# A change to a kernel

A Trainium2 kernel in Tile. Each change is traced through the code before it is run; then its result is given, and at the end why.

## The inputs

From the reference program:

~~~python
D_MODEL = 1024
BATCH = 1
SEQ = 1024
DEPTH = 1
DEC_BATCH = 8
DEC_SEQ = 16
PAST_LEN = 512
CHUNK = 64
MIX_WIDTH = D_MODEL
DN_WIDTH = MIX_WIDTH // 2
DN_HEADS = 4
DN_HEAD_DIM = DN_WIDTH // DN_HEADS
CONV_WIDTH = 4
CONV_CH = 3 * DN_WIDTH
POOL_WIDTH = MIX_WIDTH - DN_WIDTH
POOL_WINDOWS = (2, 4, 8, 16)
POOL_GROUPS = len(POOL_WINDOWS)
POOL_GROUP_DIM = POOL_WIDTH // POOL_GROUPS
POOL_HIST = max(POOL_WINDOWS) - 1
D_FF = 2816
N_IN = 4 * DN_WIDTH + 2 * DN_HEADS + POOL_WIDTH
EPS = 1e-6
kernel_name = "hybrid_deltanet_pool_macaron_step"
_drawn_inputs = setup_inputs
def setup_inputs(seed: int = 0) -> dict:
    key = jax.random.key(seed)
    ks = jax.random.split(key, 24)
    f32 = jnp.float32
    nrm = lambda k, shape, s: jax.random.normal(k, shape, f32) * s
    dt = jnp.exp(jax.random.uniform(ks[10], (DEPTH, DN_HEADS), f32, np.log(1e-3), np.log(1e-1)))
    return {
        "x_prompt": nrm(ks[0], (BATCH, SEQ, D_MODEL), 1.0),
        "x_sample": nrm(ks[1], (DEC_BATCH, DEC_SEQ, D_MODEL), 1.0),
        "state_delta": nrm(ks[2], (DEPTH, DEC_BATCH, DN_HEADS, DN_HEAD_DIM, DN_HEAD_DIM), 0.05),
        "state_conv": nrm(ks[3], (DEPTH, DEC_BATCH, CONV_WIDTH - 1, CONV_CH), 1.0),
        "state_pool": nrm(ks[4], (DEPTH, DEC_BATCH, POOL_HIST, POOL_WIDTH), 1.0),
        "norm_ffn1": 1.0 + nrm(ks[5], (DEPTH, D_MODEL), 0.02),
        "w_ffn1_gate": nrm(ks[6], (DEPTH, D_MODEL, D_FF), D_MODEL ** -0.5),
        "w_ffn1_up": nrm(ks[7], (DEPTH, D_MODEL, D_FF), D_MODEL ** -0.5),
        "w_ffn1_down": nrm(ks[8], (DEPTH, D_FF, D_MODEL), D_FF ** -0.5),
        "norm_mix": 1.0 + nrm(ks[9], (DEPTH, D_MODEL), 0.02),
        "w_in": nrm(ks[11], (DEPTH, D_MODEL, N_IN), D_MODEL ** -0.5),
        "conv_w": nrm(ks[12], (DEPTH, CONV_WIDTH, CONV_CH), CONV_WIDTH ** -0.5),
        "a_log": jnp.log(jax.random.uniform(ks[13], (DEPTH, DN_HEADS), f32, 1.0, 16.0)),
        "dt_bias": dt + jnp.log(-jnp.expm1(-dt)),
        "o_norm": 1.0 + nrm(ks[14], (DEPTH, DN_HEAD_DIM), 0.02),
        "w_pool": nrm(ks[15], (DEPTH, POOL_GROUPS, POOL_GROUP_DIM, POOL_GROUP_DIM), POOL_GROUP_DIM ** -0.5),
        "pool_scale": 1.0 + nrm(ks[16], (DEPTH, POOL_WIDTH), 0.02),
        "w_out": nrm(ks[17], (DEPTH, MIX_WIDTH, D_MODEL), MIX_WIDTH ** -0.5),
        "norm_ffn2": 1.0 + nrm(ks[18], (DEPTH, D_MODEL), 0.02),
        "w_ffn2_gate": nrm(ks[19], (DEPTH, D_MODEL, D_FF), D_MODEL ** -0.5),
        "w_ffn2_up": nrm(ks[20], (DEPTH, D_MODEL, D_FF), D_MODEL ** -0.5),
        "w_ffn2_down": nrm(ks[21], (DEPTH, D_FF, D_MODEL), D_FF ** -0.5),
        "norm_final": 1.0 + nrm(ks[22], (D_MODEL,), 0.02),
    }
def setup_inputs(seed=0):
    import zlib
    import numpy as np
    out = dict(_drawn_inputs(seed))
    spreads = {}
    factors = {'norm_ffn1': 4.562,
     'o_norm': 8.0,
     'pool_scale': 5.667,
     'norm_ffn2': 8.0,
     'norm_final': 2.812}
    for name, (base, spread) in spreads.items():
        noise = np.random.default_rng([zlib.crc32(name.encode()), seed]).standard_normal(out[name].shape)
        drawn = base * np.exp(spread * noise) if base else spread * noise
        out[name] = __import__('jax').numpy.asarray(drawn.astype(out[name].dtype))
    for name, factor in factors.items():
        out[name] = (out[name] * factor).astype(out[name].dtype)
    return out
~~~

## The kernel

This version passes the check below. Parts that the changes do not touch are left out, as marked.

~~~python
from contextlib import ExitStack
import concourse.bass as bass
import concourse.tile as tile
from concourse import mybir
from concourse._compat import with_exitstack
F32 = mybir.dt.float32
F32R = mybir.dt.float32r
AF = mybir.ActivationFunctionType
ALU = mybir.AluOpType
AX = mybir.AxisListType
P = 128
PRIO = 0
D = 1024
KT = D // P
DFF = 2816
NF = DFF // P
SEQ = 1024
NB, NS = 8, 16
TOK = SEQ + NB * NS
NH = 4
EPS = 1e-6
CHUNKS = [(0, 512), (512, 320), (832, 320)]
HIST = 15
WINS = (2, 4, 8, 16)
C_ID, C_TRI, C_STRIL, C_TRIS, C_STRILS, C_BLK, C_M16, C_M32, C_M64, C_NBLK, C_LOW, C_LOWS = [i * P for i in range(12)]
C_E16 = 12 * P
C_IND = C_E16 + 16
C_REC = C_IND + 8
C_END = C_REC + 64
@with_exitstack
def trunk(ctx: ExitStack, tc: tile.TileContext, xin, s0, convst, poolst, cm_in, vec_in, small_in,
# ... lines 32 to 34 left out
    V, A, G, T, SY = nc.vector, nc.scalar, nc.gpsimd, nc.tensor, nc.sync
    class Products:
        t = 0.0
        def put(self, r, time):
            self.t += time
        def matmul(self, out, lhs, rhs, **k):
            n = 1
            for d in out.shape[1:]:
                n *= d
            self.put(nc.tensor.matmul(out, lhs, rhs, **k),
                     n / 2400 + .003 if lhs.dtype == F32R else max(n, lhs.shape[-1]) / 600)
        def transpose(self, out, lhs, rhs):
            self.put(nc.tensor.transpose(out, lhs, rhs), out.shape[-1] / 1200)
    T = Products()
    const = ctx.enter_context(tc.tile_pool(name="const", bufs=1, side="left"))
    psum = ctx.enter_context(tc.tile_pool(name="psum", bufs=2, space=bass.MemoryType.PSUM))
    main = ctx.enter_context(tc.tile_pool(name="main", bufs=1, side="left"))
    uid = [0]
    def nm(s):
        uid[0] += 1
        return f"{s}_{uid[0]}"
    def pt(tag, shape=None):
        t = psum.tile([P, 512], F32, tag=tag, name=nm("ps_" + tag))
        return t
    vec = const.tile([P, 32 + 48 + 8 + 1], F32, tag="vec", name="vec")
    SY.dma_start(vec, vec_in)
    ident = const.tile([P, P], F32, tag="ident", name="ident")
    ones = const.tile([P, P], F32, tag="ones", name="ones")
    V.memset(ones, 1.0)
    epst = const.tile([P, 1], F32, tag="epst", name="epst")
# ... lines 65 to 67 left out
    SIZE = {f"A{i}": 2048 for i in range(7)} | {f"B{i}": 2560 for i in range(7)} | {f"R{i}": 1024 for i in range(4)}
    SIZE |= {"Q": 2048} | {f"O{i}": 1024 for i in range(7)}
    SIZE |= {f"x{c}{i}": KT // 2 * n for c, (_, n) in enumerate(CHUNKS) for i in range(2)}
    def region(tag, dt=F32):
        return main.tile([P, SIZE[tag]], dt, tag=tag, name=nm(tag))
    for tag in SIZE:
        region(tag)
    X = [None] * 3
    def x_new(c):
        X[c] = [region(f"x{c}{i}").rearrange("p (k n) -> p k n", k=KT // 2) for i in range(2)]
    def x_dma(c, dram, back=False):
        o, n = CHUNKS[c][0] * KT, KT // 2 * CHUNKS[c][1]
        for i in range(2):
            t, d = X[c][i].rearrange("p k n -> p (k n)"), dram[:, o + i * n:o + (i + 1) * n]
            SY.dma_start(d if back else t, t if back else d)
    def xk(c, k):
        return X[c][k // 4][:, k % 4, :]
    class Slots:
        def __init__(self):
            self.mem, self.n = {}, {}
        def place(self, t, *items):
            o = 0
            for tag, cols, bufs in items:
                for _ in range(bufs):
                    self.mem.setdefault(tag, []).append(t[:, o:o + cols])
                    o += cols
            assert o <= t.shape[-1], (o, items)
        def get(self, tag, *dims, slot=None):
            ring = self.mem[tag]
            if slot is None:
                slot = self.n.get(tag, 0)
                self.n[tag] = slot + 1
            size = 1
            for d in dims:
                size *= d
            t = ring[slot % len(ring)][:, :size]
            if len(dims) == 2:
                t = t.rearrange("p (a b) -> p a b", a=dims[0])
            if len(dims) == 3:
                t = t.rearrange("p (a b c) -> p a b c", a=dims[0], b=dims[1])
            return t
    W = {}
    pending = []
    def pace(ins):
        if pending:
            with tc.issue_after(ins):
                pending.pop(0)()
    def weights(raws, splits):
        W.update(raws=raws, splits=splits, i=0)
    def load_unit(src, e=None):
        i = W["i"]
        W["i"] += 1
        m = src.shape[-1]
        raw = region(W["raws"][i % len(W["raws"])])[:, :m]
        pace(SY.dma_start(raw, src).ins)
        hi, lo = [region(t, F32R)[:, :m] for t in W["splits"][i % len(W["splits"])]]
        A.copy(hi, raw)
        (e or V).tensor_sub(lo, raw, hi.bitcast(F32))
        return [t.rearrange("p (k c) -> p k c", c=P) for t in (hi, lo)]
    def load_mix(src, kind):
        with tc.high_priority(offset=300):
            return load_unit(src, G if kind in "o" else V)
    def mm3(out, whi, wlo, mhi, mlo, start, stop):
        T.matmul(out, whi, mhi, start=start, stop=False)
        T.matmul(out, whi, mlo, start=False, stop=False)
        T.matmul(out, wlo, mhi, start=False, stop=stop)
    def rstd_parts(c, tmp, r, fast=True):
        o, n = CHUNKS[c]
        acc = None
        for k in range(KT):
            s = tmp("nacc" if k == 0 else "nsq")[:, :n]
            A.activation(s, xk(c, k), AF.Square)
            if acc is None:
                acc = s
            else:
                V.tensor_add(acc, acc, s)
        if fast:
            yield
            yield from rstd_rest(n, acc, r)
        else:
            ss = pt("d")[:, :n]
            T.matmul(ss, ones, acc, start=True, stop=True)
            A.activation(r, ss, AF.Sqrt, bias=epst, scale=1.0 / D)
            V.reciprocal(r, r)
    def rstd_rest(n, acc, r):
        at = [min(i, n - P) for i in range(0, n, P)]
# ... lines 154 to 156 left out
        rt = const.tile([P, 4], F32, tag="rt", name=nm("rt"), bufs=3)[:, :len(at)]
# ... lines 158 to 163 left out
        A.copy(r, pr)
    def rstd_of(c, tmp, r, fast):
        for _ in rstd_parts(c, tmp, r, fast):
            pass
        return r
    def scale_split(c, wi, hi, lo):
        for k in range(KT):
            w = vec[:, wi * 8 + k:wi * 8 + k + 1]
            A.mul(hi[k], xk(c, k), w)
            V.scalar_tensor_tensor(lo[k], xk(c, k), w, hi[k].bitcast(F32), ALU.mult, ALU.subtract)
    def h_tiles(c):
        n = CHUNKS[c][1]
        t = [region(f"A{i}", F32R).rearrange("p (k n) -> p k n", n=n) for i in range(4)]
        return [[t[2 * j + k // 4][:, k % 4, :] for k in range(KT)] for j in range(2)]
    PAIRS = ((256, "A", (0, 0)), (320, "B", (1, 2)))
    STEPS = "B11 B21 T2 T1 T3 T4 B22".split()
    def halves(p):
        n, _, cs = PAIRS[p]
        return [[X[c][i][:, :, j * n:(j + 1) * n] if p == 0 else X[c][i] for i in range(2)] for j, c in enumerate(cs)]
    def operands(p, wi, RS):
        n, reg, cs = PAIRS[p]
        ns = Slots()
        op, turn = {}, [0]
        def split(name, src):
            t = region(f"{reg}{STEPS.index(name)}", F32R)[:, :8 * n].rearrange("p (s k n) -> p s k n", s=2, k=4)
            A.copy(t[:, 0], src)
            turn[0] += 1
            e = V if (name in ("B11", "T1") if RS else turn[0] % 2) else G
            e.tensor_sub(t[:, 1], src, t[:, 0].bitcast(F32))
            op[name] = [[t[:, s, k, :] for k in range(4)] for s in range(2)]
        def norm(c):
            m = CHUNKS[c][1]
            r = RS.get(c)
            if r is None:
                if not ns.mem:
                    ns.place(region(f"{reg}6"), ("nacc", 512, 1), ("nsq", 512, 2), ("r", 512, 1))
                r = ns.get("r", m)
                for _ in rstd_parts(c, lambda tag: ns.get(tag, 512), r):
                    yield op
            for k in range(KT):
                V.scalar_tensor_tensor(xk(c, k), xk(c, k), vec[:, wi * 8 + k:wi * 8 + k + 1], r, ALU.mult, ALU.mult)
                if k == 3:
                    yield op
            yield op
        (l1, l2), (r1, r2) = halves(p)
        for c in cs[:1 + p]:
            yield from norm(c)
        split("B11", l1)
        V.tensor_sub(l1, l1, r1)
        yield op
        split("T1", l1)
        yield op
        split("B21", l2)
        V.tensor_sub(r1, r2, r1)
        yield op
        split("B22", r2)
        yield op
        V.scalar_tensor_tensor(r2, l1, -1.0, r2, ALU.mult, ALU.subtract)
        split("T2", r2)
        yield op
        split("T3", r1)
        yield op
        V.scalar_tensor_tensor(l2, r2, -1.0, l2, ALU.mult, ALU.subtract)
        split("T4", l2)
        yield op
    def plain(f, units, cs, H, RS, fs, gk):
        g, u = units
        for c in cs:
            n = CHUNKS[c][1]
            pg, pu = pt("a")[:, :n], pt("b")[:, :n]
            for ps, (whi, wlo) in ((pg, g), (pu, u)):
                for k in range(KT):
                    mm3(ps, whi[:, k, :], wlo[:, k, :], H[c][0][k], H[c][1][k], k == 0, k == KT - 1)
            sg, su, go = fs.get("sg", n), fs.get("su", n), fs.get("go", 2, n)
            V.tensor_mul(sg, pg, RS[c])
            A.activation(sg, sg, AF.Silu)
            V.tensor_mul(su, pu, RS[c])
            V.tensor_mul(sg, sg, su)
            A.copy(go[:, 0], sg)
            G.tensor_sub(go[:, 1], sg, go[:, 0].bitcast(F32))
            SY.dma_start(gk[c][f].rearrange("p (s n) -> p s n", s=2), go.bitcast(F32))
    def gate_up(p, op, fs, wg, wu, gk, beside=lambda f: None):
        n, _, cs = PAIRS[p]
        gs = Slots()
        if p == 0:
            gs.place(region("x00"), ("p1", n, 2), ("c2", n, 2), ("c3", n, 2), ("sum", 512, 1))
            gs.place(region("x01", F32R), ("go", 4 * n, 2))
        else:
            gs.place(region("x10"), ("p1", n, 2), ("c2", n, 2))
            gs.place(region("x11"), ("c3", n, 2), ("sum", 512, 1))
            for i in range(2):
                gs.place(region(f"x2{i}", F32R), ("go", 4 * n, 1))
        for i in range(4):
            gs.place(region(f"R{i}"), ("raw", 1024, 1))
        gs.place(region("Q"), ("raw", 1024, 1), ("s", 512, 2))
        ring = [0]
        def piece(*src, more=None):
            t = region(f"O{ring[0] % 7}", F32R)
            ring[0] += 1
            hi, lo = t[:, :512], t[:, 512:]
            if len(src) == 2:
                t = gs.get("s", 512)
                G.tensor_add(t, *src)
                src = [t]
            src = src[0]
            if more:
                G.tensor_add(more[0], src, more[1])
            A.copy(hi, src)
            V.tensor_sub(lo, src, hi.bitcast(F32))
            return [x.rearrange("p (k c) -> p k c", k=4) for x in (hi, lo)]
        def product(ps, w, name, start=True, stop=True):
            (whi, wlo), (hhi, hlo) = w, op[name]
            for k in range(4):
                T.matmul(ps, whi[:, k, :], hhi[k], start=start and k == 0, stop=False, skip_group_check=True)
                T.matmul(ps, whi[:, k, :], hlo[k], start=False, stop=False, skip_group_check=True)
                T.matmul(ps, wlo[:, k, :], hhi[k], start=False, stop=stop and k == 3, skip_group_check=True)
        def load(f):
            raws = gs.get("raw", 1024), gs.get("raw", 1024)
            SY.dma_start(raws[0], wg[f])
            pace(SY.dma_start(raws[1], wu[f]).ins)
            return [r[:, i * 512:(i + 1) * 512] for r in raws for i in range(2)]
        def early(f):
            g1, g2, u1, u2 = w = load(f)
            be = pt("c")[:, :n]
            sm = gs.get("sum", 512)
            product(be, piece(u1, u2, more=(sm, g1)), "T1")
            c3 = gs.get("c3", n)
            A.mul(c3, be, -1.0)
            return w, c3, sm
        def keep(f, j, go, src):
            A.copy(go[:, 2 * j], src)
            G.tensor_sub(go[:, 2 * j + 1], src, go[:, 2 * j].bitcast(F32))
            d = gk[cs[j]][f].rearrange("p (s n) -> p s n", s=2)
            SY.dma_start(d[:, :, j * n:(j + 1) * n] if p == 0 else d, go[:, 2 * j:2 * j + 2].bitcast(F32))
        def tail(f, u2, al, p1, go):
            product(al, piece(u2), "T4", False, True)
            V.scalar_tensor_tensor(p1, al, -1.0, p1, ALU.mult, ALU.mult)
            keep(f, 0, go, p1)
        last = nxt = None
        for i, f in enumerate(fs):
            al, ga = pt("a")[:, :n], pt("b")[:, :n]
            p1, c2, go = gs.get("p1", n), gs.get("c2", n), gs.get("go", 4, n)
            if i == 0:
                nxt = early(f)
            (g1, g2, u1, u2), c3, sm = nxt
            product(al, piece(g1), "B11", True, True)
            A.copy(p1, al)
            product(ga, piece(g2), "B21")
            V.tensor_add(p1, p1, ga)
            A.activation(p1, p1, AF.Silu)
            if last:
                tail(*last)
            product(al, piece(sm), "T2", False, True)
            V.tensor_sub(c2, al, c3)
            de = pt("d")[:, :n]
            product(de, piece(sm, g2), "B22")
            V.tensor_add(c2, c2, de)
            A.activation(c2, c2, AF.Silu)
            if i + 1 < len(fs):
                nxt = early(fs[i + 1])
            product(al, piece(g1, u1), "T3", False, True)
            V.tensor_sub(c3, c3, al)
            G.tensor_mul(c2, c2, c3)
            keep(f, 1, go, c2)
            last = (f, u2, al, p1, go)
            beside(f)
        tail(*last)
    def down(c, wd, home, beside, done):
        n = CHUNKS[c][1]
        cuts = [(f0, min(8, NF - f0)) for f0 in range(0, NF, 8)]
        beside = iter(beside)
        groups = [(0, 1)] + [(d,) for d in range(2, KT)]
        for ds in groups:
            ps = {d: pt("d")[:, :n] for d in ds}
            for f0, m in cuts:
                for d in ds:
                    whi, wlo = load_unit(wd[d][:, f0 * P:(f0 + m) * P])
                    for i in range(m):
                        f = f0 + i
                        mm3(ps[d], whi[:, i, :], wlo[:, i, :], home[f][:, :n], home[f][:, n:], f == 0, f == NF - 1)
                    next(beside, None)
            for d in ds:
                V.scalar_tensor_tensor(xk(c, d), ps[d], 0.5, xk(c, d), ALU.mult, ALU.add)
                if done:
                    done(d)
        for _ in beside:
            pass
    SPLITS = (("O0", "O1"), ("O2", "O3"), ("O4", "O5"))
    def half_step(wi, wg, wu, gk, early):
        first = wi == 0
        src = xin if first else x_keep
        n, reg, cs = PAIRS[1]
        weights(("R0", "R1", "R2", "R3"), SPLITS)
        fs, ns = Slots(), Slots()
        rows = []
        for i in range(6):
            t = region(f"A{i}", F32R)
            rows += [t[:, j * n:(j + 1) * n] for j in range(6)]
        H = {c: [rows[16 * j + 8 * s:16 * j + 8 * s + 8] for s in range(2)] for j, c in enumerate(cs)}
        fs.place(region("x00"), ("sg", n, 2), ("su", n, 2))
        fs.place(region("x01", F32R), ("go", 2 * n, 2))
        ns.place(region("B6"), ("nacc", 512, 1), ("nsq", 512, 2))
        rq = region("Q")
        RS = {c: rq[:, j * 512:j * 512 + n] for j, c in enumerate(cs)}
        def norm(c):
            rstd_of(c, lambda tag: ns.get(tag, 512), RS[c], True)
        units = []
        for c, w in ((1, wg), (2, wu)):
            if first and c == 1:
                units.append(load_unit(w[0]))
            if first:
                x_new(c)
                x_dma(c, xin)
            scale_split(c, wi, *H[c])
            if not units or c == 2:
                units.append(load_unit(w[0]))
            if first and c == 1:
                SY.dma_start(ident, cm_in[:, :P])
            norm(c)
            if not first:
                x_dma(c, x_keep, True)
        for f in range(early):
            plain(f, units if f == 0 else (load_unit(wg[f]), load_unit(wu[f])), cs, H, RS, fs, gk)
        op = None
        for op in operands(1, wi, RS):
            pass
        nxt = [None, None]
        def beside(f):
            if f == early:
                x_new(0)
                x_dma(0, src)
            if f == early + 1:
                nxt[0] = operands(0, wi, {})
            if f > early:
                nxt[1] = next(nxt[0], nxt[1])
        gate_up(1, op, range(early, NF), wg, wu, gk, beside)
        for op in nxt[0]:
            nxt[1] = op
        fetch(1, gk, "B0", "B1", "B2", "B3", "B4", "B5")
        gate_up(0, nxt[1], range(NF), wg, wu, gk)
        rest()
    def downs(wd, gk, src, done=lambda c: None, after=lambda c: ()):
        weights(("R0", "R1", "O6"), SPLITS)
        x_new(1)
        fetch_x(1, src)
        fetch(0, gk, "B6", "x20", "x21", *[f"A{i}" for i in range(7)])
        x_new(0)
        fetch_x(0, src)
        down(1, wd, homes[1], (), done(1))
        rest()
        fetch(0, gk, "B0", "B1")
        rest()
        x_new(2)
        fetch(2, gk, "B2", "B3", "B4", "B5")
        fetch_x(2, src)
        down(0, wd, homes[0], after(1), done(0))
        rest()
        fetch(2, gk, "B6", "B0")
        rest()
        down(2, wd, homes[2], after(0), done(2))
        for _ in after(2):
            pass
        homes.clear()
    homes = {}
    def fetch(c, gk, *where):
        homes.setdefault(c, [])
        out = homes[c]
        n = 2 * CHUNKS[c][1]
        for tag in where:
            t = region(tag, F32R)
            for i in range(min(SIZE[tag] // n, NF - len(out))):
                f = len(out)
                out.append(t[:, i * n:(i + 1) * n])
                pending.append(lambda f=f: SY.dma_start(out[f].bitcast(F32), gk[c][f]))
    def fetch_x(c, dram):
        o, n = CHUNKS[c][0] * KT, KT // 2 * CHUNKS[c][1]
        for i in range(2):
            pending.append(lambda i=i: SY.dma_start(X[c][i].rearrange("p k n -> p (k n)"), dram[:, o + i * n:o + (i + 1) * n]))
    def rest():
        while pending:
            pending.pop(0)()
    half_step(0, wg1, wu1, g_keep, 4)
    downs(wd1, g_keep, xin)
    weights(("R0", "R1", "O6"), SPLITS)
    ms = Slots()
    mt = ms.get
    WIDE = HIST + 512 + NB * (HIST + NS)
    cm = region("Q")[:, :C_END]
    SY.dma_start(cm, cm_in)
    def cmat(c):
        return cm[:, c:c + P]
# ... lines 455 to 467 left out
    rb = mt("rstd", 640)
# ... lines 469 to 485 left out
    wab = const.tile([P, KT, 16], F32R, tag="wab", name="wab")
    A.copy(wab[:, :, 0:8], wabr)
    V.tensor_sub(wab[:, :, 8:16], wabr, wab[:, :, 0:8].bitcast(F32))
    S = [None] * NH
    free = [mt("S", P) for _ in range(5)]
    def ms_extra(t, n):
        return {tag: t[:, i * n:(i + 1) * n] for i, tag in enumerate(("k", "q", "gate"))}
    R = [mt("big", 512), rb[:, :320], rb[:, 320:]]
    ROWS = ((0, 1, 2, 0), (1, 0, 2, 1))
    def mix_block(blk, hb, extra, zrow):
# ... lines 496 to 498 left out
        H = [hb[c] for c in chunks]
        RS = R[0] if blk == 0 else rb
# ... lines 501 to 522 left out
            def col(i, w=4):
                return sc[:, i, :nu * 4].rearrange("p (u h) -> p u h", h=4)
            def bc(t):
                return t.unsqueeze(1).to_broadcast([P, nu, NH])
# ... lines 527 to 559 left out
        def project(w, evac):
            whi, wlo = w
            for i, ((o, n), (hi, lo)) in enumerate(zip(offs, H)):
                ps = pt("a")[:, :n]
                for k in range(KT):
                    mm3(ps, whi[:, k, :], wlo[:, k, :], hi[k], lo[k], k == 0, k == KT - 1)
                    if k % 4 == 4 - 1 and k < KT - 1:
                        yield 0
                with tc.high_priority(offset=PRIO):
                    evac(i, o, n, ps)
                yield 0
        def history(raw, hst, i, o, n, ps):
            m = min(o + n, 512) - o
            V.tensor_mul(raw[:, hst + o:hst + o + m], ps[:, :m], RS[:, o:o + m])
            if m < n:
                sv = raw[:, hst + 512:hst + 512 + NB * (hst + NS)].rearrange("p (b t) -> p b t", b=NB)
                V.tensor_mul(sv[:, :, hst:], ps[:, m:].rearrange("p (b t) -> p b t", b=NB),
                     RS[:, 512:640].rearrange("p (b t) -> p b t", b=NB))
# ... lines 578 to 602 left out
        def out_part(h, *parts):
            for j in range(2):
                w = load_mix(wout[2 * h + j], 'o')
                for (o, n), c in zip(offs, chunks):
                    for d in range(4):
                        po = pt("d")[:, :n]
                        for i, (hi, lo) in enumerate(parts):
                            mm3(po, w[0][:, 4 * i + d, :], w[1][:, 4 * i + d, :], hi[:, o:o + n], lo[:, o:o + n], i == 0, i == 1)
                        x = xk(c, 4 * j + d)
                        with tc.high_priority(offset=0):
                            V.tensor_add(x, x, po)
                        yield 0
        def oz_split(src, hi=None, lo=None, e=None):
            if hi is None:
                hi, lo = mt("ozh", 640), mt("ozl", 640)
            A.copy(hi[:, :nt], src)
            (e or V).tensor_sub(lo[:, :nt], src, hi[:, :nt].bitcast(F32))
            return hi, lo
        def p3(n):
            return pt("b")[:, :n * P].rearrange("p (u c) -> p u c", c=P)
        def get(tag, n, *dims):
            return mt(tag, 4, *dims)[:, :n] if n > 1 else mt(tag + "s", 1, *dims)
        def prework(h, q, k, v, samp):
# ... lines 626 to 644 left out
            DT = get("DT", n, P)
# ... lines 646 to 688 left out
        def inverse(pw):
# ... lines 690 to 704 left out
            def xrow(u, m):
                o = 16 * m if m < 8 else 128 + 8 * (m - 8) - 8
                return Xs[:, u, o + m + 1:o + 16]
# ... lines 708 to 717 left out
            U = pw["U"]
# ... lines 719 to 777 left out
            def finish():
                po = pt("c")[:, :P]
                T.transpose(po, osb, ident)
                gv = gate[:, pw["c0"] + u * P:pw["c0"] + (u + 1) * P]
                V.scalar_tensor_tensor(gv, gv, vec[:, 88:89], po, ALU.mult, ALU.mult)
# ... lines 783 to 866 left out
        def row_of(tag, h):
            row = 0 if tag == "v" else ROWS[blk][h]
            return extra[tag] if row == 2 else mt(tag, 640, slot=row)
        def proj(h):
            k = yield from conv_proj(1, h)
            q = yield from conv_proj(0, h)
            return k, q
        def gate_proj(h):
            gate = row_of("gate", h)
            wgt = load_mix(win[12 + h], 'g')
            yield from project(wgt, lambda i, o, n, ps: V.tensor_mul(gate[:, o:o + n], ps, RS[:, o:o + n]))
            A.activation(gate[:, :nt], gate[:, :nt], AF.Silu)
            return gate
# ... lines 880 to 915 left out
        def mapped(g, z, wpl):
            for o, n in offs:
                ps = pt("d")[:, :n]
                T.matmul(ps, wpl, z[:, o:o + n], start=True, stop=True)
                A.mul(z[:, o:o + n], ps, vec[:, 80 + g:81 + g])
# ... lines 921 to 969 left out
    def pair(acc, *sq):
        turn = [0]
        def get(tag):
            if tag == "nacc":
                return acc
            turn[0] += 1
            return sq[turn[0] % 2]
        return get
# ... lines 978 to 980 left out
    ahead = region("B4")
    z2 = ahead[:, 1536:]
    ahead = ms_extra(ahead, 512)
    blocks = {"A": mix_block(0, hb, ahead, lambda g: z2 if g % 2 == 0 else mt("z", WIDE))}
    def second():
        rows = []
        for tag in ("A0", "A1", "A2", "A3", "B4"):
            t = region(tag, F32R)
            rows += [t[:, i * 320:(i + 1) * 320] for i in range(SIZE[tag] // 320)]
        hb = {c: [rows[16 * (c - 1) + 8 * s:16 * (c - 1) + 8 * s + 8] for s in range(2)] for c in (1, 2)}
        for c in (1, 2):
            scale_split(c, 1, *hb[c])
        blocks["B"] = mix_block(1, hb, kept, lambda g: mt("z", WIDE))
        yield 1.5
    kept = {}
    def spill():
        x_dma(0, x_keep, True)
        kept.update(ms_extra(region("x00"), 640))
        xs = region("x01")
        ms.place(xs, ("S8", 1024, 1), ("kds", P, 2), ("vss", P, 2), ("ATs", P, 2), ("Us", P, 2))
        yield 0
    def task(name):
        b, w = name[0], name[1]
        if w == "H":
            return second()
        if w == "X":
            return spill()
        return blocks[b](w, int(name[2]))
    names = [b + w + str(h) for b in "AB" for w in "pvgmowycnx" for h in range(NH)] + ["Ad0", "Bd0", "Ar0", "BH0", "BX0"]
    names += ["B" + w + str(h) for w in "tzs" for h in range(NH)]
    after = {n: set() for n in names}
    def rule(n, *before):
        after[n].update(before)
    def prev(n, k=1):
        i = int(n[2]) - k
        return n[:2] + str(i) if i >= 0 else "A" + n[1] + str(i + NH) if n[0] == "B" and "A" + n[1] + "0" in after else None
# ... lines 1017 to 1053 left out
    assert not [n for n in fill if n not in names] and len(set(fill)) == len(fill)
    T.t = 0.0
    done, live = {}, {}
    cur = None
    left = list(urgent)
# ... lines 1059 to 1062 left out
        if cur is None and fill and all(i in done for i in after[fill[0]]):
# ... lines 1064 to 1093 left out
    half_step(2, wg2, wu2, g_keep, 4)
# ... lines 1095 to 1097 left out
    def square(c):
        def add(d):
            n = CHUNKS[c][1]
            t = nt.get("nsq" if d else "nacc", n)
            A.activation(t, xk(c, d), AF.Square)
            if d:
                V.tensor_add(squares[c], squares[c], t)
            else:
                squares[c] = t
        return add
# ... lines 1108 to 1141 left out
_OUTS = [("y", (P, KT * TOK)), ("pdelta", (NH, P, P)), ("pconv", (P, 36)), ("ppool", (P, 60)),
         ("sdelta", (NH, P, NB * P)), ("sconv", (P, 12 * NB * 3)), ("spool", (4, P, NB * HIST))]
def kernel(**inputs):
# ... lines 1145 to 1150 left out
    xin = np.concatenate([xT[:, :, o:o + n].transpose(1, 0, 2).reshape(P, KT * n) for o, n in CHUNKS], axis=1)
    def downs(w):
        return w.reshape(NF, P, KT, P).transpose(2, 1, 0, 3).reshape(KT, P, NF * P)
    def cols(w):
        return w.reshape(KT, P, -1, P).transpose(2, 1, 0, 3).reshape(-1, P, KT * P)
# ... lines 1156 to 1180 left out
    args = [nc.dram_tensor(k, v.shape, mybir.dt.from_np(v.dtype), kind="ExternalInput").ap() for k, v in arrays.items()]
    args += [nc.dram_tensor("out_" + k, s, F32, kind="ExternalOutput").ap() for k, s in _OUTS]
    args.append(nc.dram_tensor("x_keep", (P, KT * TOK), F32, kind="Internal").ap())
    args += [nc.dram_tensor(f"g_keep{c}", (NF, P, 2 * n), F32, kind="Internal").ap() for c, (_, n) in enumerate(CHUNKS)]
# ... lines 1185 to 1202 left out
~~~

## The check

Each version is built for the chip and then run in the instruction-level simulator with its race detector on. The run must end, and the outputs must be finite and agree with the reference within bounds. A version can fail by a data race, a semaphore race, a deadlock, NaN or inf, wrong values, a read of memory that it has not written, or a refusal by the build. The simulator fills memory that was never written with NaN and refuses most reads of bytes that still belong to an earlier tile. Tile gives a tile its slot at its first write; tiles of one tag take their slots in the order in which the code first writes them, while other ready work may be reordered; a deadlock over slots is found when the kernel is built. The race detector takes semaphore waits and drains, with what follows from them, as order. Queue order serves between TensorE's matmuls and transposes, except in the row-tile case below; on another engine it does not order a compute instruction's write after an earlier compute instruction's read, whatever the distance. It also counts as data races, when nothing orders them, two engines on one PSUM bank and 32-partition quadrant, reads included; two matmuls from different row tiles of one tiling mode into one bank and quadrant; and two Pool instructions in which different Q7 cores both read or both write the same 16 partitions, the cores being counted from each operand's start partition. A wait on an engine's compute instruction covers its earlier compute instructions. Most reads of SBUF or PSUM bytes last written under another tensor's name are refused, padding included.

## Change 1, to the kernel above

~~~diff
--- before.py
+++ after.py
@@ -108,25 +108,35 @@
             return t
     W = {}
     pending = []
-    def pace(ins):
-        if pending:
-            with tc.issue_after(ins):
+    def pace(ins, most=1):
+        with tc.issue_after(ins):
+            for _ in range(min(most, len(pending))):
                 pending.pop(0)()
     def weights(raws, splits):
         W.update(raws=raws, splits=splits, i=0)
-    def load_unit(src, e=None):
+    def load_unit(src, rows=None, e=None):
         i = W["i"]
         W["i"] += 1
-        m = src.shape[-1]
+        m = len(rows) * P if rows else src.shape[-1]
         raw = region(W["raws"][i % len(W["raws"])])[:, :m]
-        pace(SY.dma_start(raw, src).ins)
+        if rows:
+            o = 0
+            while o < len(rows):
+                n = 1
+                while o + n < len(rows) and rows[o + n] == rows[o] + n:
+                    n += 1
+                ins = SY.dma_start(raw[:, o * P:(o + n) * P], src[:, rows[o] * P:(rows[o] + n) * P]).ins
+                o += n
+        else:
+            ins = SY.dma_start(raw, src).ins
+        pace(ins)
         hi, lo = [region(t, F32R)[:, :m] for t in W["splits"][i % len(W["splits"])]]
         A.copy(hi, raw)
         (e or V).tensor_sub(lo, raw, hi.bitcast(F32))
         return [t.rearrange("p (k c) -> p k c", c=P) for t in (hi, lo)]
     def load_mix(src, kind):
         with tc.high_priority(offset=300):
-            return load_unit(src, G if kind in "o" else V)
+            return load_unit(src, None, G if kind in "o" else V)
     def mm3(out, whi, wlo, mhi, mlo, start, stop):
         T.matmul(out, whi, mhi, start=start, stop=False)
         T.matmul(out, whi, mlo, start=False, stop=False)
@@ -175,39 +185,28 @@
         n = CHUNKS[c][1]
         t = [region(f"A{i}", F32R).rearrange("p (k n) -> p k n", n=n) for i in range(4)]
         return [[t[2 * j + k // 4][:, k % 4, :] for k in range(KT)] for j in range(2)]
-    PAIRS = ((256, "A", (0, 0)), (320, "B", (1, 2)))
     STEPS = "B11 B21 T2 T1 T3 T4 B22".split()
-    def halves(p):
-        n, _, cs = PAIRS[p]
-        return [[X[c][i][:, :, j * n:(j + 1) * n] if p == 0 else X[c][i] for i in range(2)] for j, c in enumerate(cs)]
-    def operands(p, wi, RS):
-        n, reg, cs = PAIRS[p]
+    N = CHUNKS[1][1]
+    N0 = CHUNKS[0][1]
+    def operands(wi):
         ns = Slots()
+        ns.place(region("B6"), ("nacc", 512, 1), ("nsq", 512, 2), ("r", 512, 1))
         op, turn = {}, [0]
         def split(name, src):
-            t = region(f"{reg}{STEPS.index(name)}", F32R)[:, :8 * n].rearrange("p (s k n) -> p s k n", s=2, k=4)
+            t = region(f"B{STEPS.index(name)}", F32R)[:, :8 * N].rearrange("p (s k n) -> p s k n", s=2, k=4)
             A.copy(t[:, 0], src)
             turn[0] += 1
-            e = V if (name in ("B11", "T1") if RS else turn[0] % 2) else G
-            e.tensor_sub(t[:, 1], src, t[:, 0].bitcast(F32))
+            (V if turn[0] % 2 else G).tensor_sub(t[:, 1], src, t[:, 0].bitcast(F32))
             op[name] = [[t[:, s, k, :] for k in range(4)] for s in range(2)]
-        def norm(c):
-            m = CHUNKS[c][1]
-            r = RS.get(c)
-            if r is None:
-                if not ns.mem:
-                    ns.place(region(f"{reg}6"), ("nacc", 512, 1), ("nsq", 512, 2), ("r", 512, 1))
-                r = ns.get("r", m)
-                for _ in rstd_parts(c, lambda tag: ns.get(tag, 512), r):
-                    yield op
+        (l1, l2), (r1, r2) = X[1], X[2]
+        for c in (1, 2):
+            r = ns.get("r", N)
+            for _ in rstd_parts(c, lambda tag: ns.get(tag, 512), r):
+                yield op
             for k in range(KT):
                 V.scalar_tensor_tensor(xk(c, k), xk(c, k), vec[:, wi * 8 + k:wi * 8 + k + 1], r, ALU.mult, ALU.mult)
-                if k == 3:
+                if k % 4 == 3:
                     yield op
-            yield op
-        (l1, l2), (r1, r2) = halves(p)
-        for c in cs[:1 + p]:
-            yield from norm(c)
         split("B11", l1)
         V.tensor_sub(l1, l1, r1)
         yield op
@@ -226,37 +225,8 @@
         V.scalar_tensor_tensor(l2, r2, -1.0, l2, ALU.mult, ALU.subtract)
         split("T4", l2)
         yield op
-    def plain(f, units, cs, H, RS, fs, gk):
-        g, u = units
-        for c in cs:
-            n = CHUNKS[c][1]
-            pg, pu = pt("a")[:, :n], pt("b")[:, :n]
-            for ps, (whi, wlo) in ((pg, g), (pu, u)):
-                for k in range(KT):
-                    mm3(ps, whi[:, k, :], wlo[:, k, :], H[c][0][k], H[c][1][k], k == 0, k == KT - 1)
-            sg, su, go = fs.get("sg", n), fs.get("su", n), fs.get("go", 2, n)
-            V.tensor_mul(sg, pg, RS[c])
-            A.activation(sg, sg, AF.Silu)
-            V.tensor_mul(su, pu, RS[c])
-            V.tensor_mul(sg, sg, su)
-            A.copy(go[:, 0], sg)
-            G.tensor_sub(go[:, 1], sg, go[:, 0].bitcast(F32))
-            SY.dma_start(gk[c][f].rearrange("p (s n) -> p s n", s=2), go.bitcast(F32))
-    def gate_up(p, op, fs, wg, wu, gk, beside=lambda f: None):
-        n, _, cs = PAIRS[p]
-        gs = Slots()
-        if p == 0:
-            gs.place(region("x00"), ("p1", n, 2), ("c2", n, 2), ("c3", n, 2), ("sum", 512, 1))
-            gs.place(region("x01", F32R), ("go", 4 * n, 2))
-        else:
-            gs.place(region("x10"), ("p1", n, 2), ("c2", n, 2))
-            gs.place(region("x11"), ("c3", n, 2), ("sum", 512, 1))
-            for i in range(2):
-                gs.place(region(f"x2{i}", F32R), ("go", 4 * n, 1))
-        for i in range(4):
-            gs.place(region(f"R{i}"), ("raw", 1024, 1))
-        gs.place(region("Q"), ("raw", 1024, 1), ("s", 512, 2))
-        ring = [0]
+    def gate_up(wi, wg, wu, gk, H, RB, cs, ahead):
+        gs, ring = Slots(), [0]
         def piece(*src, more=None):
             t = region(f"O{ring[0] % 7}", F32R)
             ring[0] += 1
@@ -271,76 +241,137 @@
             A.copy(hi, src)
             V.tensor_sub(lo, src, hi.bitcast(F32))
             return [x.rearrange("p (k c) -> p k c", k=4) for x in (hi, lo)]
-        def product(ps, w, name, start=True, stop=True):
-            (whi, wlo), (hhi, hlo) = w, op[name]
+        def product(ps, w, hs, start=True, stop=True):
             for k in range(4):
+                (whi, wlo), (hhi, hlo) = w, hs
                 T.matmul(ps, whi[:, k, :], hhi[k], start=start and k == 0, stop=False, skip_group_check=True)
                 T.matmul(ps, whi[:, k, :], hlo[k], start=False, stop=False, skip_group_check=True)
                 T.matmul(ps, wlo[:, k, :], hhi[k], start=False, stop=stop and k == 3, skip_group_check=True)
-        def load(f):
+        def load(f, most=1):
             raws = gs.get("raw", 1024), gs.get("raw", 1024)
             SY.dma_start(raws[0], wg[f])
-            pace(SY.dma_start(raws[1], wu[f]).ins)
+            pace(SY.dma_start(raws[1], wu[f]).ins, most)
             return [r[:, i * 512:(i + 1) * 512] for r in raws for i in range(2)]
-        def early(f):
-            g1, g2, u1, u2 = w = load(f)
-            be = pt("c")[:, :n]
-            sm = gs.get("sum", 512)
-            product(be, piece(u1, u2, more=(sm, g1)), "T1")
-            c3 = gs.get("c3", n)
+        def keep(f, c, go, src):
+            A.copy(go[:, 0], src)
+            G.tensor_sub(go[:, 1], src, go[:, 0].bitcast(F32))
+            SY.dma_start(gk[c][f].rearrange("p (s n) -> p s n", s=2), go.bitcast(F32))
+        H0 = [[H[s][4 * i:4 * i + 4] for s in range(2)] for i in range(2)]
+        def gated0(f, pg, pu):
+            sg, su, go = cs.get("sg", N0), cs.get("su", N0), cs.get("go", 2, N0)
+            V.tensor_mul(sg, pg, RB)
+            A.activation(sg, sg, AF.Silu)
+            yield
+            V.tensor_mul(su, pu, RB)
+            V.tensor_mul(sg, sg, su)
+            keep(f, 0, go, sg)
+            yield
+        def temps():
+            gs.place(region("x10"), ("p1", N, 2), ("c2", N, 2))
+            gs.place(region("x11"), ("c3", N, 2), ("sum", 512, 1))
+            for i in range(2):
+                gs.place(region(f"x2{i}", F32R), ("go1", 2 * N, 1), ("go2", 2 * N, 1))
+        def fifth(w):
+            be, sm, c3 = pt("c")[:, :N], gs.get("sum", 512), gs.get("c3", N)
+            product(be, piece(w[2], w[3], more=(sm, w[0])), op["T1"])
             A.mul(c3, be, -1.0)
-            return w, c3, sm
-        def keep(f, j, go, src):
-            A.copy(go[:, 2 * j], src)
-            G.tensor_sub(go[:, 2 * j + 1], src, go[:, 2 * j].bitcast(F32))
-            d = gk[cs[j]][f].rearrange("p (s n) -> p s n", s=2)
-            SY.dma_start(d[:, :, j * n:(j + 1) * n] if p == 0 else d, go[:, 2 * j:2 * j + 2].bitcast(F32))
-        def tail(f, u2, al, p1, go):
-            product(al, piece(u2), "T4", False, True)
-            V.scalar_tensor_tensor(p1, al, -1.0, p1, ALU.mult, ALU.mult)
-            keep(f, 0, go, p1)
-        last = nxt = None
-        for i, f in enumerate(fs):
-            al, ga = pt("a")[:, :n], pt("b")[:, :n]
-            p1, c2, go = gs.get("p1", n), gs.get("c2", n), gs.get("go", 4, n)
-            if i == 0:
-                nxt = early(f)
-            (g1, g2, u1, u2), c3, sm = nxt
-            product(al, piece(g1), "B11", True, True)
+            return c3, sm
+        def left_gate(al, g1, g2):
+            p1, ga = gs.get("p1", N), pt("b")[:, :N]
+            w1 = piece(g1)
+            product(al, w1, op["B11"])
             A.copy(p1, al)
-            product(ga, piece(g2), "B21")
+            w2 = piece(g2)
+            product(ga, w2, op["B21"])
             V.tensor_add(p1, p1, ga)
             A.activation(p1, p1, AF.Silu)
-            if last:
-                tail(*last)
-            product(al, piece(sm), "T2", False, True)
+            return p1, w1, w2
+        def right_gate(al, sm, g2, c3):
+            c2, de = gs.get("c2", N), pt("d")[:, :N]
+            product(al, piece(sm), op["T2"], False)
             V.tensor_sub(c2, al, c3)
-            de = pt("d")[:, :n]
-            product(de, piece(sm, g2), "B22")
+            product(de, piece(sm, g2), op["B22"])
             V.tensor_add(c2, c2, de)
             A.activation(c2, c2, AF.Silu)
-            if i + 1 < len(fs):
-                nxt = early(fs[i + 1])
-            product(al, piece(g1, u1), "T3", False, True)
+            return c2
+        def right_up(f, al, g1, u1, c2, c3):
+            product(al, piece(g1, u1), op["T3"], False)
             V.tensor_sub(c3, c3, al)
-            G.tensor_mul(c2, c2, c3)
-            keep(f, 1, go, c2)
-            last = (f, u2, al, p1, go)
-            beside(f)
-        tail(*last)
+            V.tensor_mul(c2, c2, c3)
+            keep(f, 2, gs.get("go2", 2, N), c2)
+        def left_up(f, al, w4, p1):
+            product(al, w4, op["T4"], False)
+            V.scalar_tensor_tensor(p1, al, -1.0, p1, ALU.mult, ALU.mult)
+            keep(f, 1, gs.get("go1", 2, N), p1)
+        gs.place(region("Q"), ("raw", 1024, 1), ("s", 512, 2))
+        for i in range(4):
+            gs.place(region(f"R{i}"), ("raw", 1024, 1))
+        build = operands(wi)
+        op = None
+        for f in range(ahead):
+            g1, g2, u1, u2 = load(f)
+            pg, pu = pt("b")[:, :N0], pt("a")[:, :N0]
+            done = gated0(f, pg, pu)
+            product(pg, piece(g1), H0[0], True, False)
+            product(pg, piece(g2), H0[1], False, True)
+            next(done)
+            product(pu, piece(u1), H0[0], True, False)
+            product(pu, piece(u2), H0[1], False, True)
+            next(done)
+            for _ in range(3):
+                op = next(build, op)
+        for op in build:
+            pass
+        temps()
+        for f in range(ahead, NF):
+            g1, g2, u1, u2 = w = load(f)
+            c3, sm = fifth(w)
+            al = pt("a")[:, :N]
+            p1, w1, w2 = left_gate(al, g1, g2)
+            pg, pu = pt("b")[:, :N0], pt("c")[:, :N0]
+            done = gated0(f, pg, pu)
+            product(pg, w1, H0[0], True, False)
+            product(pg, w2, H0[1], False, True)
+            next(done)
+            c2 = right_gate(al, sm, g2, c3)
+            product(pu, piece(u1), H0[0], True, False)
+            right_up(f, al, g1, u1, c2, c3)
+            w4 = piece(u2)
+            product(pu, w4, H0[1], False, True)
+            next(done)
+            left_up(f, al, w4, p1)
+        yield
+        last = None
+        nxt = None
+        for f in range(ahead):
+            if not nxt:
+                w = load(f, 3)
+                nxt = w, fifth(w)
+            (g1, g2, u1, u2), (c3, sm) = nxt
+            al = pt("a")[:, :N]
+            p1, _, _ = left_gate(al, g1, g2)
+            if last:
+                left_up(last[0], last[1], piece(last[2]), last[3])
+            c2 = right_gate(al, sm, g2, c3)
+            if f + 1 < ahead:
+                w = load(f + 1, 3)
+                nxt = w, fifth(w)
+            right_up(f, al, g1, u1, c2, c3)
+            last = f, al, u2, p1
+        left_up(last[0], last[1], piece(last[2]), last[3])
     def down(c, wd, home, beside, done):
         n = CHUNKS[c][1]
-        cuts = [(f0, min(8, NF - f0)) for f0 in range(0, NF, 8)]
+        fs = list(home)
+        cuts = [(i, fs[i:i + 8]) for i in range(0, NF, 8)]
         beside = iter(beside)
         groups = [(0, 1)] + [(d,) for d in range(2, KT)]
         for ds in groups:
             ps = {d: pt("d")[:, :n] for d in ds}
-            for f0, m in cuts:
+            for at, cut in cuts:
                 for d in ds:
-                    whi, wlo = load_unit(wd[d][:, f0 * P:(f0 + m) * P])
-                    for i in range(m):
-                        f = f0 + i
-                        mm3(ps[d], whi[:, i, :], wlo[:, i, :], home[f][:, :n], home[f][:, n:], f == 0, f == NF - 1)
+                    whi, wlo = load_unit(wd[d], cut)
+                    for i, f in enumerate(cut):
+                        mm3(ps[d], whi[:, i, :], wlo[:, i, :], home[f][:, :n], home[f][:, n:], at + i == 0, at + i == NF - 1)
                     next(beside, None)
             for d in ds:
                 V.scalar_tensor_tensor(xk(c, d), ps[d], 0.5, xk(c, d), ALU.mult, ALU.add)
@@ -349,92 +380,75 @@
         for _ in beside:
             pass
     SPLITS = (("O0", "O1"), ("O2", "O3"), ("O4", "O5"))
-    def half_step(wi, wg, wu, gk, early):
+    AHEAD = 6
+    def half_step(wi, wg, wu, gk):
         first = wi == 0
         src = xin if first else x_keep
-        n, reg, cs = PAIRS[1]
-        weights(("R0", "R1", "R2", "R3"), SPLITS)
-        fs, ns = Slots(), Slots()
-        rows = []
-        for i in range(6):
-            t = region(f"A{i}", F32R)
-            rows += [t[:, j * n:(j + 1) * n] for j in range(6)]
-        H = {c: [rows[16 * j + 8 * s:16 * j + 8 * s + 8] for s in range(2)] for j, c in enumerate(cs)}
-        fs.place(region("x00"), ("sg", n, 2), ("su", n, 2))
-        fs.place(region("x01", F32R), ("go", 2 * n, 2))
-        ns.place(region("B6"), ("nacc", 512, 1), ("nsq", 512, 2))
-        rq = region("Q")
-        RS = {c: rq[:, j * 512:j * 512 + n] for j, c in enumerate(cs)}
-        def norm(c):
-            rstd_of(c, lambda tag: ns.get(tag, 512), RS[c], True)
-        units = []
-        for c, w in ((1, wg), (2, wu)):
-            if first and c == 1:
-                units.append(load_unit(w[0]))
-            if first:
+        x_new(0)
+        for i in range(2):
+            for j in range(2):
+                o = i * 4 * N0 + j * 2 * N0
+                SY.dma_start(X[0][i][:, 2 * j:2 * j + 2, :].rearrange("p k n -> p (k n)"), src[:, o:o + 2 * N0])
+        if first:
+            for c in (1, 2):
                 x_new(c)
-                x_dma(c, xin)
-            scale_split(c, wi, *H[c])
-            if not units or c == 2:
-                units.append(load_unit(w[0]))
-            if first and c == 1:
-                SY.dma_start(ident, cm_in[:, :P])
-            norm(c)
-            if not first:
+                pending.append(lambda c=c: x_dma(c, xin))
+        else:
+            for c in (1, 2):
                 x_dma(c, x_keep, True)
-        for f in range(early):
-            plain(f, units if f == 0 else (load_unit(wg[f]), load_unit(wu[f])), cs, H, RS, fs, gk)
-        op = None
-        for op in operands(1, wi, RS):
+        H = h_tiles(0)
+        cs = Slots()
+        cs.place(region("A4"), ("sg", N0, 2), ("su", N0, 1), ("rb", N0, 1))
+        cs.place(region("A5", F32R), ("go", 2 * N0, 2))
+        ns = Slots()
+        ns.place(region("A6"), ("nacc", 512, 1), ("nsq", 512, 2))
+        RB = cs.get("rb", N0)
+        if first:
+            SY.dma_start(ident, cm_in[:, :P])
+        scale_split(0, wi, *H)
+        rstd_of(0, lambda tag: ns.get(tag, 512), RB, True)
+        run = gate_up(wi, wg, wu, gk, H, RB, cs, AHEAD)
+        next(run)
+        homes.clear()
+        rows = list(range(AHEAD, NF)) + list(range(AHEAD))
+        fetch(1, gk, rows[:18], *[f"A{i}" for i in range(6)])
+        for _ in run:
             pass
-        nxt = [None, None]
-        def beside(f):
-            if f == early:
-                x_new(0)
-                x_dma(0, src)
-            if f == early + 1:
-                nxt[0] = operands(0, wi, {})
-            if f > early:
-                nxt[1] = next(nxt[0], nxt[1])
-        gate_up(1, op, range(early, NF), wg, wu, gk, beside)
-        for op in nxt[0]:
-            nxt[1] = op
-        fetch(1, gk, "B0", "B1", "B2", "B3", "B4", "B5")
-        gate_up(0, nxt[1], range(NF), wg, wu, gk)
+        fetch(1, gk, rows[18:], "A6", "B0")
         rest()
     def downs(wd, gk, src, done=lambda c: None, after=lambda c: ()):
         weights(("R0", "R1", "O6"), SPLITS)
         x_new(1)
         fetch_x(1, src)
-        fetch(0, gk, "B6", "x20", "x21", *[f"A{i}" for i in range(7)])
-        x_new(0)
-        fetch_x(0, src)
+        rest()
+        rows = list(range(NF))
+        fetch(0, gk, rows[:14], *[f"B{i}" for i in range(1, 7)], "x20", "x21")
         down(1, wd, homes[1], (), done(1))
         rest()
-        fetch(0, gk, "B0", "B1")
+        fetch(0, gk, rows[14:], "A0", "A1", "A2", "A3")
         rest()
-        x_new(2)
-        fetch(2, gk, "B2", "B3", "B4", "B5")
-        fetch_x(2, src)
+        fetch(2, gk, rows[:4], "B0")
         down(0, wd, homes[0], after(1), done(0))
         rest()
-        fetch(2, gk, "B6", "B0")
+        fetch(2, gk, rows[4:], "B1", "B2", "B3", "B4", "B5")
+        x_new(2)
+        fetch_x(2, src)
         rest()
         down(2, wd, homes[2], after(0), done(2))
         for _ in after(2):
             pass
-        homes.clear()
     homes = {}
-    def fetch(c, gk, *where):
-        homes.setdefault(c, [])
-        out = homes[c]
+    def fetch(c, gk, rows, *where):
+        out = homes.setdefault(c, {})
         n = 2 * CHUNKS[c][1]
+        left = list(rows)
         for tag in where:
             t = region(tag, F32R)
-            for i in range(min(SIZE[tag] // n, NF - len(out))):
-                f = len(out)
-                out.append(t[:, i * n:(i + 1) * n])
+            for i in range(min(SIZE[tag] // n, len(left))):
+                f = left.pop(0)
+                out[f] = t[:, i * n:(i + 1) * n]
                 pending.append(lambda f=f: SY.dma_start(out[f].bitcast(F32), gk[c][f]))
+        assert not left
     def fetch_x(c, dram):
         o, n = CHUNKS[c][0] * KT, KT // 2 * CHUNKS[c][1]
         for i in range(2):
@@ -442,7 +456,7 @@
     def rest():
         while pending:
             pending.pop(0)()
-    half_step(0, wg1, wu1, g_keep, 4)
+    half_step(0, wg1, wu1, g_keep)
     downs(wd1, g_keep, xin)
     weights(("R0", "R1", "O6"), SPLITS)
     ms = Slots()
@@ -1091,7 +1105,7 @@
     SY.dma_start(pconv, cout.rearrange("p t j -> p (t j)"))
     SY.dma_start(sconv, scout.rearrange("p t b j -> p (t b j)"))
     SY.dma_start(ppool, ucar.rearrange("p g t -> p (g t)"))
-    half_step(2, wg2, wu2, g_keep, 4)
+    half_step(2, wg2, wu2, g_keep)
     nt = Slots()
     nt.place(region("Q"), ("nacc", 512, 1), ("nsq", 512, 1), ("r", 512, 2))
     squares = {}
~~~

### Trace

1. The diff, hunk by hunk.
- `pace`: opens `issue_after` always and pops up to `most` pending closures.
- `load_unit`: gains `rows`; loads runs of 128-column blocks. `load_mix` passes `None` for it.
- `operands`: only chunks 1 and 2, into B0..B6, with norm scratch in B6.
- `plain` is removed; `gate_up` becomes a generator with one `yield`. PSUM tags a, b, c, d; regions Q, R0..R3, O0..O6, x10..x21.
- `down`: walks `list(home)` in stored order.
- `half_step`: chunk 0 in x00/x01, H in A0..A3, scratch in A4..A6, `AHEAD = 6`.
- `downs`, `fetch`: homes become dicts placed in different regions; `x_new(0)` goes away.

2. `pace`. With nothing pending the `issue_after` block traces no instruction, so it has no edges to add. With `most=3` three DMAs on SY get NoSync edges to an earlier SY DMA, from earlier code to later. No cycle comes from that alone.

3. `load_unit`. Does a cut index correctly? `homes[1]` order is 6..21, then 0..5. Cuts: 6..13, 14..21, 0..5; each is one run, columns 768:1792, 1792:2816, 0:768 of `wd[d]`, with raw widths 1024, 1024, 768. `ins` is always set. Start is at `at + i == 0`, stop at 21. `home[f]` uses the real f, and whi block i holds row `cut[i]`: matched.

4. `operands`: is X[1] loaded before it is read? First half: pending is [x_dma 1, x_dma 2]. `load(0)` pops the first, before the first `next(build)` squares `xk(1, k)`. In trip 0 the three nexts stop at latest at the yield for k == 7 of chunk 1, or earlier if rstd_rest yields. `load(1)` pops chunk 2 before trip 1's nexts. Closed by the order `load(f)` then `next(build, op)`.
Second half: X[1] and X[2] remain from `downs`, and `x_dma(c, x_keep, True)` is traced before the in-place scaling; Tile tracks that write-after-read.
B6: scratch takes 512+1024+512 = 2048 of 2560 columns. `split("B22", ...)` makes the next B6 tile after both norms have used r. The old one has no later reader.
Yields: at least 13, against 18 nexts; `next(build, op)` returns `op` if exhausted, and `for op in build` drains the rest. `op` holds all seven names.

5. Slot sizes. A4: 1024+512+512 = 2048. A5: 2048. A6: 1536. Q: 1024+1024 = 2048. x10: 1280. x11: 640+512 = 1152 of 1280. x20/x21: 640+640 = 1280. The assertion in `place` holds.

6. The weight ring: can a piece be overwritten while still needed? The seven O tags are reused in turn, and a fresh tile waits for its predecessor's release, so use after seven further pieces could be a cycle. Phase one per f: u1+u2, w1, w2, sm, sm+g2, u1, g1+u1, w4. w1 and w2 are last used in `product(pg, w2, H0[1], False, True)`, before the piece of sm. w4 serves pu and `left_up` with no piece between. No piece survives even three more allocations.

7. Raw ring of five in phase two. f uses slots 2f and 2f+1 modulo 5. `left_up` of f reads u2 in trip f+1, ahead of `load(f + 2)`, which takes slots 2f+4 and 2f. Slot 2f held g1/g2, last read by `right_up(f)` in trip f. `sum` has one slot: `fifth(f+1)` writes it after `right_gate(f)` has read it. p1 and c3 need two live copies and have two. Sound.

8. PSUM. Phase one per f: a: al; b: ga, pg; c: be, pu; d: de. Two banks each, eight in all. ga is read by `V.tensor_add(p1, p1, ga)` before the next trip's b tiles; be by `A.mul(c3, be, -1.0)`. al lives one trip, or across the boundary with its successor in phase two: two slots. pu spans `right_up`, whose matmuls target another bank, so its partial sum keeps its written bits. al takes B11 with start, then T2, T3, T4 without: the Trainium skill's PSUM page says a matmul without `first_mm` adds where the bit is set, and its bank sees no other `first_mm`. That is the earlier order of sums, with the same signs.

9. `gated0`: being a generator, it runs at the two `next(done)` calls, after pg's and pu's last matmul respectively. RB is written by `rstd_of` beforehand, 512 columns; `ident` is loaded before that in the first half. H0[0] covers k 0..3 and matches `g1 = raw[:, 0:512]`. H is unnormalised, and RB multiplies both pg and pu. Values agree.

10. `temps()` makes new x10..x21 tiles after the build is drained, so X[1], X[2] have no later readers there. After the generator's yield, `fetch(1, ...)` retakes A0..A5: H, sg, su, rb and go appear only in phase one. Phase two never calls `gated0`.

11. Is a row fetched from DRAM before it is written? rows[:18] = 6..21, 0, 1. Six loads pop three each; `load(5)`, in trip 4, pops rows 21, 0, 1. `left_up(0)` ran in trip 1 and `left_up(1)` in trip 2, so both stores precede. Row 21 came from phase one. Rows 2..5 go to A6 (3) and B0 (1) after the run, when op B11 is finished.

12. `downs` capacities. Chunk 0: B1..B6 two each, x20/x21 one each: 14; then A0..A3 two each: 8. Chunk 2: B0 four, B1..B5 up to twenty for 18. Each `assert not left` holds. A0..A3 and B0 are retaken after `down(1)`, B1..B5 and x20/x21 after `down(0)`; `rest()` separates them.
Where does X[0] come from now that its reload is gone? `half_step` fills x00/x01 and only reads them; no temporary sits there any longer. So `down(0)` adds to the raw residual, and the mixer finds it resident. In the second half it comes from `x_keep` chunk 0, written by `spill`. `homes.clear()` runs before the next `fetch(1)`.

13. Left-out lines: the final norm, `rstd_rest` and others could use a region or the name `N`; nothing printed shows a conflict.

14. Weighing. No fault was found. The riskiest access is the early fetch of rows 0 and 1 while phase two runs, closed by `left_up(last[0], ...)` preceding `load(f + 1, 3)` in each trip; next is the unreloaded X[0], closed by `gate_up` no longer placing slots in x00/x01. The forecast is that the version passes, with the residual doubt in unseen lines.

Verdict before the run: it passes the check (chance of passing: 86 in 100).

### Result

The version passed the check. It also gave the right result on a Trainium2 chip.

## Why change 1 passed

A near version deadlocked:

~~~text
DeadlockException: Deadlock detected!
Tile x01_1017_9370 (needed by I-9805, InstDMACopy from kernel.py::840) is waiting for a slot of tag 'x01' of pool 'main' (bufs=1); all of that tag's slots are held by x01_34_105.
Tile Q_1402_12430 (needed by I-12435, InstDMACopy from kernel.py::252) is waiting for a slot of tag 'Q' of pool 'main' (bufs=1); all of that tag's slots are held by Q_668_6708.
Tile x20_586_6002 (needed by I-6018, InstDMACopy from kernel.py::452) is waiting for a slot of tag 'x20' of pool 'main' (bufs=1); all of that tag's slots are held by x20_499_5289.
[cut]
~~~

From that version to this one (the hunks that bear on the fault; 6 others are left out):

~~~diff
--- before.py
+++ after.py
@@ -411,22 +412,24 @@
         homes.clear()
         rows = list(range(AHEAD, NF)) + list(range(AHEAD))
-        fetch(1, gk, rows[:21], *[f"A{i}" for i in range(7)])
+        fetch(1, gk, rows[:18], *[f"A{i}" for i in range(6)])
         for _ in run:
             pass
+        fetch(1, gk, rows[18:], "A6", "B0")
         rest()
-        fetch(1, gk, rows[21:], "B0")
     def downs(wd, gk, src, done=lambda c: None, after=lambda c: ()):
         weights(("R0", "R1", "O6"), SPLITS)
         x_new(1)
         fetch_x(1, src)
+        rest()
         rows = list(range(NF))
-        fetch(0, gk, rows[:12], *[f"B{i}" for i in range(1, 7)])
+        fetch(0, gk, rows[:14], *[f"B{i}" for i in range(1, 7)], "x20", "x21")
         down(1, wd, homes[1], (), done(1))
         rest()
-        fetch(0, gk, rows[12:], "A0", "A1", "A2", "A3", "A4")
-        fetch(2, gk, rows[:8], "x20", "x21", "B0")
+        fetch(0, gk, rows[14:], "A0", "A1", "A2", "A3")
+        rest()
+        fetch(2, gk, rows[:4], "B0")
         down(0, wd, homes[0], after(1), done(0))
         rest()
-        fetch(2, gk, rows[8:], "B1", "B2", "B3", "B4")
+        fetch(2, gk, rows[4:], "B1", "B2", "B3", "B4", "B5")
         x_new(2)
         fetch_x(2, src)
~~~

The easiest place to break is x20/x21, which must serve both as fetch homes and as X[2]. The passing version puts chunk 0 rows there: `fetch(0, gk, rows[:14], ..., "x20", "x21")`. Their last readers are in `down(0, ...)`, traced before `x_new(2)`. Chunk 2's own rows go to B0 and `"B1", "B2", "B3", "B4", "B5"`.

The near version had `fetch(2, gk, rows[:8], "x20", "x21", "B0")`, so x20 held chunk 2's rows 0 and 1. Counting names ties this to the message. After x20_499 come x21 and B0 (2), then 24 units of three tiles plus 8 PSUM tiles in `down(0)` (80), then B1 to B4 (4). The next name is x20_586, made by `x_new(2)`, so I-6018 is likely the load from `fetch_x(2, src)`.

It waits for x20_499, which every output block d of `down(2)` still reads. The residual add for d = 0 and 1 needs x20_586. Those adds free the two `"d"` PSUM slots, without which d = 2 to 7 cannot run. That is a cycle.

The code and the message show that main has one slot per tag; it is freed only after its tile's last access, here the last read. The x01 and Q lines are likely downstream.

The trace in hindsight. The forecast was right. Step 12 decided it: "B1..B5 and x20/x21 after `down(0)`" is the true order and rules out the near version's cycle, though the step does not spell out that X[2] must not share a tag with chunk 2's homes. Step 14 names rows 0 and 1 and the resident X[0] as riskiest instead.

Step 7 is false in "f uses slots 2f and 2f+1 modulo 5": phase one has already made 22 loads, 44 gets, so phase two uses 2f+4 and 2f modulo 5, and the slot of f that `load(f + 2)` retakes is 2f+4, not 2f. The spacing, and so its conclusion, holds.

Steps 6 and 8 say "Phase one per f", but their lists fit only the trips of `for f in range(ahead, NF)`. The six trips before them make the pieces g1, g2, u1 and u2 and hold pg in tag b and pu in tag a. Each of those pieces is used at once, so both conclusions stand.

Step 13 leaves unseen lines open; the pass, in the simulator and on the chip, settles that doubt for this version.

To carry over. When fetch targets are moved among single-slot tags, check that no operand of a stage sits in the tag that the same stage's residual or output tile must take before that operand's last read, above all where PSUM slots are freed only by that residual add.
